# Two-layer network with RWKV scan, dilated attention, convolution and routed experts

A Trainium2 kernel in Tile, and a series of changes to it. Each change is traced through the code, then its result is given.

The kernel runs a float32 network of two layers over 256 tokens of width 1024. Dense products split each operand into a high and a low part, and `mm3` sums three matmuls of these parts in PSUM. `wave` is a generator that handles a share of the heads in four chunks of 64 tokens: it builds the masked products `Z`, inverts a triangular matrix by levels, and carries a state `St` from chunk to chunk. `pump` advances every generator in `chains` by one yield between dense matmuls, so scan, attention and dense work interleave over the engines. Tiles come from tagged pools with fixed slot counts, PSUM has eight banks under tag "b", and the framework derives the semaphores from the tile accesses.

## The inputs

The reference program's inputs, by name, type and shape:

~~~text
x: float32 [1, 256, 1024]
positions: int32 [1, 256]
ln_in_g: float32 [1024]
ln_in_b: float32 [1024]
w_in: float32 [2, 1024, 14112]
conv_w: float32 [2, 3, 1024]
rwkv_mu: float32 [2, 3360]
rwkv_w0: float32 [2, 1024]
rwkv_w2: float32 [2, 64, 1024]
rwkv_a0: float32 [2, 1024]
rwkv_a2: float32 [2, 64, 1024]
rwkv_g2: float32 [2, 160, 1024]
rwkv_v0: float32 [1, 1024]
rwkv_v1: float32 [1, 1024, 32]
rwkv_v2: float32 [1, 32, 1024]
rwkv_k_k: float32 [2, 1024]
rwkv_k_a: float32 [2, 1024]
rwkv_r_k: float32 [2, 16, 64]
rwkv_lnx_g: float32 [2, 1024]
rwkv_lnx_b: float32 [2, 1024]
p_a: float32 [2, 1024, 1024]
p_b: float32 [2, 1024, 1024]
p_c: float32 [2, 512, 1024]
w_o: float32 [2, 1024, 1024]
ln1_g: float32 [2, 1024]
ln1_b: float32 [2, 1024]
w_router: float32 [1024, 16]
router_bias: float32 [16]
w_gate: float32 [2, 16, 1024, 512]
w_up: float32 [2, 16, 1024, 512]
w_down: float32 [2, 16, 512, 1024]
ln2_g: float32 [2, 1024]
ln2_b: float32 [2, 1024]
~~~

## The kernel

This version passes the check below. Parts that the changes do not touch are left out, as marked.

~~~python
import math
import numpy as np
import concourse.bass as bass
import concourse.tile as tile
from concourse import mybir
F32 = mybir.dt.float32
F32R = mybir.dt.float32r
I32 = mybir.dt.int32
AF = mybir.ActivationFunctionType
ALU = mybir.AluOpType
AX = mybir.AxisListType
PSUM = bass.MemoryType.PSUM
D = 1024
S = 256
DEPTH = 2
KC = D // 128
NE = 16
CAP = 64
ALPHA = (2 * DEPTH) ** 0.25
LN_EPS = 1e-5
GN_EPS = 1e-5 * 64
C_DECAY = math.exp(-0.5)
GROUPS = ((128, 1), (512, 4), (2048, 16))
NEG = -1e30
FAR = 10000.0
O_GATE, O_CONV, O_RWKV, O_ATTN = 0, 3072, 6144, 9504
def _cm(v):
    return np.ascontiguousarray(v.reshape(-1, 128).T)
def _constants():
# ... lines 30 to 36 left out
    s = (p % 64)[:, None]
    strict = (s < t[None]).astype(np.float64)
    incl = (s <= t[None]).astype(np.float64)
    out["zmask"] = np.concatenate([incl, strict, strict, incl], axis=1)
    s, t = (p % 32)[:, None], t[None, :32]
    lev = [(s // (2 * m) == t // (2 * m)) & (s % (2 * m) < m) & (t % (2 * m) >= m) for m in (1, 2, 4, 8, 16)]
    out["lev"] = np.concatenate(lev, axis=1).astype(np.float64)
    out["eye32"] = (s == t).astype(np.float64)
    t = np.arange(64)
    out["blk"] = (p[:, None] // 64 == p[None] // 64).astype(np.float64)
    out["tri"] = (p[:, None] < p[None]).astype(np.float64)
    out["ones"] = np.ones((128, 128))
    out["alpha"] = ALPHA * np.eye(128)
    am = []
    for window, d in GROUPS:
        i = (128 + p)[:, None]
        j = np.arange(256)[None]
        ok = (j <= i) & ((i - j) % d == 0) & (i - j <= window)
        am.append(np.where(ok, 0.0, NEG))
    out["amask"] = np.concatenate(am, axis=1)
    out["place"] = np.broadcast_to(t[None] - FAR, (128, 64))
    inv = np.float32(500000.0) ** (-np.arange(0, 16, 2, dtype=np.float32) / np.float32(16))
    out["invf"] = np.broadcast_to(inv.astype(np.float64), (128, 8))
    out["before"] = np.broadcast_to(np.where(np.tril(np.ones((4, 4)), -1), -1e-37, 0.0).reshape(1, 16), (128, 16))
    mixer = ("scanm", "zmask", "lev", "eye32", "blk", "amask")
    off, cols = {}, ([], [])
    for k, v in out.items():
        i = int(k in mixer)
        off[k] = (i, sum(c.shape[1] for c in cols[i]), v.shape[1])
        cols[i].append(v.astype(np.float32))
    return off, [np.ascontiguousarray(np.concatenate(c, axis=1)) for c in cols]
_PCOLS = [("mu_r", 8), ("mu_k", 8), ("mu_v", 8), ("mu_l", 3), ("k_a", 8), ("w0", 8), ("a0", 8), ("v0", 8), ("k_k", 8),
          ("r_k", 8), ("lnx_g", 8), ("lnx_b", 8), ("conv", 24), ("lx_g", 8), ("lx_b", 8), ("l1_g", 8), ("l1_b", 8)]
_POFF = {}
# ... lines 71 to 74 left out
NPC = _n
NDV = _POFF["k_k"]
NPAR = 2 * NPC + KC * NE + NE
STAGES = [(name, j) for stages in ("wave 0", "conv 0123", "wave 1", "attn 0", "wave 2", "attn 1", "wave 3", "p_a 0123", "p_c 0123")
# ... lines 79 to 81 left out
    def wave(j):
        return [("w_in", O_RWKV + i * 1024 + 256 * j, 0) for i in range(3)]
    def attn(hh):
        return [("w_in", O_ATTN + i * 1536 + g * 512 + hh * 256, 1) for g in range(3) for i in range(3)]
    def under(name, j):
        i = 0 if name == "p_a" else 2
        return [("w_in", O_GATE + i * 1024 + 256 * j, 0), (name, 256 * j, 1 if name == "p_c" else 0)]
# ... lines 89 to 100 left out
def _layout(inp):
# ... lines 102 to 126 left out
    def tiles(w, c, rows):
        k = w.shape[0] // 128
        t = w[:, c:c + 256].reshape(k, 128, 256).transpose(1, 0, 2)
        if rows:
            return [t[:, o:o + 4].reshape(128, 1024) for o in range(0, k, 4)]
        return [t[:, :, o:o + 128].reshape(128, 1024) for o in (0, 128)]
    wm, wl = [], []
    for l in range(DEPTH):
        w = f["w_in"][l]
        src = {n: f[n][l] for n in ("w_in", "p_a", "p_b", "p_c", "w_o")}
        wm.append(np.stack([t for n, c, rows in _order() for t in tiles(src[n], c, rows)]))
        lora = np.concatenate([w[:, O_RWKV + 3072:O_RWKV + 3360], f["rwkv_v1"][max(l - 1, 0)]], axis=1)
        wl.append(np.concatenate([lora[:, a:b].reshape(KC, 128, b - a).transpose(1, 0, 2).reshape(128, KC * (b - a))
                                  for a, b in ((0, 128), (128, 208), (208, 320))], axis=1))
    arr["wm"] = np.stack(wm)
    arr["wl"] = np.stack(wl)
    lo = np.zeros((DEPTH, 4, 128, 4, 256), np.float32)
    for l in range(DEPTH):
        for j in range(4):
            c = slice(256 * j, 256 * j + 256)
            lo[l, j, :64, 0] = f["rwkv_w2"][l][:, c]
            lo[l, j, 64:, 0] = f["rwkv_a2"][l][:, c]
            lo[l, j, :80, 1] = f["rwkv_g2"][l][:80, c]
            lo[l, j, :80, 2] = f["rwkv_g2"][l][80:, c]
            lo[l, j, :32, 3] = f["rwkv_v2"][max(l - 1, 0)][:, c]
    arr["lo"] = lo.reshape(DEPTH, 4, 128, 1024)
    we = []
    for n in ("w_gate", "w_up"):
        w = f[n].reshape(DEPTH, NE, 4, 2, 128, 512).transpose(0, 1, 2, 4, 3, 5)
        we.append(w.reshape(DEPTH, NE, 4, 128, 1024))
    w = f["w_down"].reshape(DEPTH, NE, 2, 2, 128, 2, 512).transpose(0, 1, 5, 2, 4, 3, 6)
    we.append(w.reshape(DEPTH, NE, 4, 128, 1024))
    arr["we"] = np.concatenate(we, axis=2)
    arr["norms"] = np.stack([f["ln_in_g"], f["ln_in_b"]] + [f[n][l] for l in range(DEPTH)
                            for n in ("ln1_g", "ln1_b", "ln2_g", "ln2_b")])
    arr["x"] = f["x"].reshape(S, D)
    arr["pos"] = np.ascontiguousarray(f["positions"].reshape(2, 128).T)
    return {k: np.ascontiguousarray(v) for k, v in arr.items()}
N4, N2, NG, NP, NZ, NSM, NSS, AHEAD, AHEAD_E, SPLIT, NM, NT = 30, 18, 10, 2, 1, 16, 2, 5, 34, 2, 14, 17
LAG = (1, 3)
class Net:
    def __init__(self, tc, ap, out, dbg=None):
        self.tc, self.nc, self.ap, self.out, self.dbg = tc, tc.nc, ap, out, dbg
        self.n = 0
    def _t(self, tag, bufs, shape, dt, name, pool=None):
        self.n += 1
        return (pool or self.sb).tile(list(shape), dt, tag=tag, bufs=bufs, name=f"{name}_{self.n}")
    def pair(self, shape, name, dt=F32):
        return [self.t4(shape, name, dt) for _ in range(2)]
    def t4(self, shape, name, dt=F32):
        return self._t("t4", N4, shape, dt, name)
    def t2(self, shape, name, dt=F32):
        return self._t("t2", N2, shape, dt, name, self.wk)
    def tg(self, shape, name, dt=F32):
        return self._t("tg", NG, shape, dt, name)
    def tp(self, shape, name):
        return self._t("tp", NP, shape, F32, name, self.wk)
    def tz(self, shape, name):
        return self._t("tz", NZ, shape, F32, name, self.wk)
    def sm(self, shape, name, dt=F32):
        return self._t("sm", NSM, shape, dt, name)
    def bank(self, name):
        self.n += 1
        return self.ps.tile([128, 512], F32, tag="b", bufs=8, name=f"{name}_{self.n}")
    def show(self, name, ap):
        if self.dbg is not None and name in self.dbg:
            for i in range(2):
                self.nc.sync.dma_start(self.dbg[name][:, i, :], ap[i])
    def c(self, name):
        i, o, w = self.coff[name]
        if i:
            return self.cstm[:, o:o + w]
        return self.cst[:, o - 128:o - 128 + w] if o else self.ident
    def pcol(self, t, l, name, j=0, w=1):
        o = l * (NDV if t is self.dv else NPC) + _POFF[name] + j
        return t[:, o:o + w]
    def rsqrt(self, v, name, tag="sm"):
        nc = self.nc
        n = v.shape[1]
        y = self._t(tag, 4 if tag == "nr" else NSM, [128, n], F32, name + "y")
        t = self.sm([128, n], name + "t")
        nc.vector.tensor_scalar(y.bitcast(I32), v.bitcast(I32), -0.5, 1597463007.0, op0=ALU.mult, op1=ALU.add)
        for _ in range(3):
            nc.vector.tensor_tensor(t, y, y, op=ALU.mult)
            nc.vector.scalar_tensor_tensor(t, t, -0.5, v, op0=ALU.mult, op1=ALU.mult)
            nc.vector.scalar_tensor_tensor(y, t, 1.5, y, op0=ALU.add, op1=ALU.mult)
        return y
    def norm_params(self, i):
        g = self.t4([128, D], "ng")
        b = self.t4([128, D], "nb")
        n = self.ap["norms"]
        self.nc.sync.dma_start(g, n[2 * i:2 * i + 1, :].to_broadcast([128, D]))
        self.nc.sync.dma_start(b, n[2 * i + 1:2 * i + 2, :].to_broadcast([128, D]))
        return g, b
    def norm_scale(self, st):
        nc = self.nc
        mv = self.sm([128, 2, 2], "mv")
        for i in range(2):
            nc.vector.bn_aggr(mv[:, i, :], st[:, i, :, :])
        v = self.sm([128, 2], "v")
        nc.vector.tensor_scalar(v, mv[:, :, 1], LN_EPS, None, op0=ALU.add)
        r = self.rsqrt(v, "ln", "nr")
        nm = self._t("nr", 4, [128, 2], F32, "nm")
        nc.vector.scalar_tensor_tensor(nm, mv[:, :, 0], -1.0, r, op0=ALU.mult, op1=ALU.mult)
        return r, nm
    def to_cm(self, src):
        for pr in range(KC // 2):
            ps = self.bank("tr")
            for cc in range(2):
                for i in range(2):
                    self.nc.tensor.transpose(ps[:, cc * 256 + i * 128:cc * 256 + i * 128 + 128],
                                             src[i][:, (2 * pr + cc) * 128:(2 * pr + cc) * 128 + 128], self.c("ident"))
            yield pr, ps.rearrange("p (c t) -> p c t", c=2)
    def hilo(self, hi, lo, src, eng=None):
        self.nc.scalar.copy(hi, src)
        (eng or self.nc.vector).tensor_tensor(lo, src, hi.bitcast(F32), op=ALU.subtract)
    def load(self, i):
        s, _, parts = self.plan[i]
        if self.mo is not None and not parts and len(self.inmo) < NM and (self.ahead < AHEAD_E or len(self.inmo) * NT <= self.int4 * NM):
            t = self._t("mo", NM, [128, s.shape[1]], F32, "mo", self.mo)
            self.inmo.add(i)
        else:
            t = self.t4([128, s.shape[1]], "raw")
            self.int4 += 1
        self.nc.sync.dma_start(t, s)
        self.loaded[i] = t
    def load_ahead(self, i, n):
        for j in range(i, min(n + self.ahead, len(self.plan))):
            if j not in self.loaded and (j < n + AHEAD or not self.plan[j][2]):
                self.load(j)
# ... lines 257 to 271 left out
    def next_raw(self):
        self.asked += 1
        return self.raw(self.asked - 1)
    def open_pool(self, name):
        p = self.tc.tile_pool(name=name, bufs=1)
        return p, p.__enter__()
    def split_ahead(self, eng=None):
        i = self.asked
        while i < len(self.plan) and not self.plan[i][2]:
            i += 1
        while len(self.pre) <= SPLIT and i + len(self.pre) < len(self.plan) and self.plan[i + len(self.pre)][2]:
            w = self.raw(i + len(self.pre))
            hi = self.t4(w.shape, "wh", F32R)
            lo = self.t4(w.shape, "wl", F32R)
            self.hilo(hi, lo, w, eng)
            self.pre.append((hi, lo))
    def next_parts(self):
        self.split_ahead()
        self.asked += 1
        return self.pre.pop(0)
    def mm3(self, out, lh, ll, rh, rl, first, last):
        nc = self.nc
        nc.tensor.matmul(out, lh, rh, start=first, stop=False)
        nc.tensor.matmul(out, lh, rl, start=False, stop=False)
        nc.tensor.matmul(out, ll, rh, start=False, stop=last)
    def dense_w(self, x, tiles=((0, 128), (0, 128))):
        xh, xl = x
        ps = self.bank("dw")
        for c in range(2):
# ... lines 301 to 305 left out
            k = wh.shape[1]
            for kk in range(k):
                self.mm3(ps[:m, c * 256:c * 256 + 256], wh[:, kk, o:o + m], wl[:, kk, o:o + m],
                         xh[kk // 4][:, kk % 4, :], xl[kk // 4][:, kk % 4, :], kk == 0, kk == k - 1)
                if kk % 4 == 3:
                    self.pump()
        return ps
    def dense_t(self, x):
        xh, xl = x
        ps = [self.bank("dt") for _ in range(2)]
        for hf in range(2):
            wh, wl = self.next_parts()
            for i in range(2):
                t = slice(128 * i, 128 * i + 128)
                for kk in range(4):
                    self.mm3(ps[i][:, 0:256], xh[hf][:, kk, t], xl[hf][:, kk, t], wh[:, kk, :], wl[:, kk, :],
                             hf + kk == 0, hf + kk == 4)
                self.pump()
        return ps
    def pump(self):
        for g in list(self.chains):
            try:
                next(g)
            except StopIteration:
                self.chains.remove(g)
    def drain_attention(self):
        while any(g.__name__ == "attention" for g in self.chains):
            self.pump()
    def drain(self):
        while self.chains:
            self.pump()
    def shift(self, ps, l, mu, j, dst, m=128, nch=2):
        nc = self.nc
        for c in range(nch):
            z = ps[:m, c * 256:c * 256 + 256]
            d = dst[:m, c, :]
            nc.scalar.activation(d, z, AF.Identity, scale=self.pcol(self.dv, l, mu, j + c)[:m])
            nc.vector.scalar_tensor_tensor(d[:, 1:], z[:, 0:255], self.pcol(self.par, l, mu, j + c)[:m], d[:, 1:],
                                           op0=ALU.mult, op1=ALU.add)
    def sig(self, t):
        self.nc.vector.tensor_scalar(t, t, 0.5, 0.5, op0=ALU.mult, op1=ALU.add)
    def wave(self, l, w, r, k, v, lo, lA, lG, lV, vf, yb):
# ... lines 348 to 351 left out
        for j in range(2):
            nc.tensor.matmul(ps[:, j * 256:j * 256 + 256], lo[0:64, 0, j * 128:j * 128 + 128], lA[0:64, :], start=True, stop=True)
        pa = self.bank("pa")
        for j in range(2):
            nc.tensor.matmul(pa[:, j * 256:j * 256 + 256], lo[64:128, 0, j * 128:j * 128 + 128], lA[64:128, :], start=True, stop=True)
        yield
        sg = self.t2([128, 2, 256], "sg")
        av = self.t2([128, 2, 256], "av")
        for j in range(2):
            nc.scalar.activation(sg[:, j, :], ps[:, j * 256:j * 256 + 256], AF.Tanh, bias=self.pcol(self.dv, l, "w0", j0 + j), scale=0.5)
# ... lines 362 to 366 left out
        for j in range(2):
            nc.scalar.activation(av[:, j, :], pa[:, j * 256:j * 256 + 256], AF.Tanh, bias=self.pcol(self.dv, l, "a0", j0 + j), scale=0.5)
        P = self.tp([128, 8, 65], "P")
        nc.gpsimd.memset(P[:, :, 0:1], 1.0)
        nc.scalar.activation(P[:, :, 1:65], cum, AF.Exp, scale=-C_DECAY)
        nc.scalar.activation(cum, cum, AF.Exp, scale=C_DECAY)
        iP = cum
        self.sig(av)
        yield
        if l:
            pv = self.bank("pv")
            for j in range(2):
                nc.tensor.matmul(pv[:, j * 256:j * 256 + 256], lo[0:32, 3, j * 128:j * 128 + 128], lV, start=True, stop=True)
            sv = self.t2([128, 2, 256], "sv")
            for j in range(2):
# ... lines 382 to 388 left out
            yield
        sq = self.t2([128, 2, 256], "sq")
        kk = self.t2([128, 2, 256], "kk")
        for j in range(2):
            nc.vector.tensor_scalar(kk[:, j, :], k[:, j, :], self.pcol(par, l, "k_k", j0 + j), None, op0=ALU.mult)
        nc.scalar.activation(sq, kk, AF.Square)
        f = self.t2([128, 2, 256], "f")
        for j in range(2):
            nc.vector.tensor_scalar(f[:, j, :], av[:, j, :], self.pcol(par, l, "k_a", j0 + j), self.pcol(self.dv, l, "k_a", j0 + j),
                                    op0=ALU.mult, op1=ALU.add)
        nc.vector.tensor_tensor(k, k, f, op=ALU.mult)
        yield
        ar = self.t4([128, 2, 4, 128], "ar")
        bk = self.t4([128, 2, 4, 128], "bk")
        arv = ar.rearrange("p j (c2 par) (sl t) -> p (j c2) (par sl) t", par=2, sl=2)
        bkv = bk.rearrange("p j (c2 par) (sl t) -> p (j c2) (par sl) t", par=2, sl=2)
        Pv = P.rearrange("p (jc par) t -> p jc par t", par=2)
        iPv = iP.rearrange("p (jc par) t -> p jc par t", par=2)
        def ch(t):
            return t.rearrange("p j (c2 par t) -> p (j c2) par t", par=2, t=64)
        nc.vector.tensor_tensor(bkv[:, :, 0:4:3, :], ch(k), iPv, op=ALU.mult)
        nc.vector.scalar_tensor_tensor(arv[:, :, 1:3, :], ch(kk), -1.0, Pv[:, :, :, 0:64], op0=ALU.mult, op1=ALU.mult)
        nc.vector.tensor_tensor(kk, kk, av, op=ALU.mult)
        nc.vector.tensor_tensor(bkv[:, :, 1:3, :], ch(kk), iPv, op=ALU.mult)
        yield
        nc.vector.tensor_tensor(arv[:, :, 0:4:3, :], ch(r), Pv[:, :, :, 1:65], op=ALU.mult)
        PC = self.sm([128, 2, 4], "PC")
        nc.vector.tensor_copy(PC.rearrange("p j c -> p (j c)"), P[:, :, 64])
        nb = self.bank("nb")
        for j in range(2):
            for c in range(4):
                c2, p = divmod(c, 2)
                o = (j * 2 + c2) * 2
                nc.tensor.matmul(nb[64 - 64 * p:128 - 64 * p, o:o + 2], sq[:, j, 64 * c:64 * c + 64], self.c("blk")[:, 0:128:64], start=True, stop=True)
        n2 = self.sm([128, 2, 2, 2], "n2")
        nc.vector.tensor_scalar(n2, nb[:, 0:8].rearrange("p (j c q) -> p q j c", j=2, c=2), 1e-24, None, op0=ALU.max)
        nc.vector.reciprocal(n2, n2)
        tv = self.bank("tv")
        for c2 in range(2):
            for j in range(2):
                nc.tensor.transpose(tv[:, (c2 * 2 + j) * 128:(c2 * 2 + j) * 128 + 128], v[:, j, c2 * 128:c2 * 128 + 128], self.c("ident"))
        yield
        UV = [self.t2([128, 2, 2, 2, 64], f"UV{p}") for p in range(2)]
        for p in range(2):
            h = slice(64 * p, 64 * p + 64)
            nc.scalar.copy(UV[p][h].rearrange("p a b c d -> p (a b c d)"), tv[h, :])
        for j in range(2):
            nc.vector.scalar_tensor_tensor(f[:, j, :], r[:, j, :], self.pcol(par, l, "r_k", j0 + j), k[:, j, :],
                                           op0=ALU.mult, op1=ALU.mult)
        rk = f
        for _ in range(LAG[0]):
            yield
        Z = self.tz([128, 2, 2, 4, 128], "Z")
        zm = self.c("zmask").unsqueeze(1).to_broadcast([128, 2, 256])
        for q in range(2):
            hq = slice(64 * q, 64 * q + 64)
            for j in range(2):
                zb = self.bank("zb")
                for c in range(4):
                    nc.tensor.matmul(zb[:, c * 128:c * 128 + 128], bk[hq, j, c, :], ar[hq, j, c, :], start=True, stop=True)
                nc.vector.tensor_tensor(Z[:, q, j, :, :].rearrange("p (c2 par) t -> p c2 (par t)", par=2),
                                        zb.rearrange("p (c2 t) -> p c2 t", c2=2), zm, op=ALU.mult)
                yield
        XE = self.t2([128, 2, 8, 32], "XE")
        X, E = XE[:, 0], XE[:, 1]
        Zx = Z.rearrange("p q j (c2 par) t -> p (q j c2) (par t)", par=2)
        def strict(u, a, b):
            o = (1 - u) * 128 + u * 64
            return Zx[64 * u + a:64 * u + a + 32, :, o + b:o + b + 32]
        TF = self.t2([128, 8, 64], "TF")
        nv = n2.rearrange("p q j c -> p (q j c)")
        def scaled(d, u, a, b):
            h = slice(64 * u + a, 64 * u + a + 32)
            nc.vector.tensor_tensor(d[h], strict(u, a, b), nv[h].unsqueeze(2).to_broadcast([32, 8, 32]), op=ALU.mult)
        for u in range(2):
            for a in (0, 32):
                scaled(X, u, a, a)
        yield
        bkT = self.t4([128, 2, 4, 128], "bkT")
        for j in range(2):
            tb = self.bank("tb")
            for c in range(4):
                nc.tensor.transpose(tb[:, c * 128:c * 128 + 128], bk[:, j, c, :], self.c("ident"))
            nc.scalar.copy(bkT[:, j, :, :].rearrange("p c t -> p (c t)"), tb)
        AV = []
        for p in range(2):
            h = slice(64 * p, 64 * p + 64)
            pb = self.bank("pb")
            for q in range(2):
                for j in range(2):
                    for c2 in range(2):
                        o = ((q * 2 + j) * 2 + c2) * 64
                        nc.tensor.matmul(pb[:, o:o + 64], Z[h, q, j, 2 * c2 + p, :], UV[p][h, c2, j, q, :], start=True, stop=True)
            t = self.t2([128, 2, 2, 2, 64], f"AV{p}")
            nc.scalar.copy(t.rearrange("p a b c d -> p (a b c d)"), pb)
            AV.append(t)
        yield
        TT = self.t2([128, 2, 8, 32], "TT")
        T, Tt = TT[:, 0], TT[:, 1]
        WW = self.t2([128, 2, 8, 32], "W")
        lev = self.c("lev")
        def bc(a):
            return a.unsqueeze(1).to_broadcast([128, 8, 32])
        def flat(a):
            return a.rearrange("p i t -> p (i t)")
        def prod(lhs, rhs, name):
            b = self.bank(name)
            for i in range(8):
                for h in range(4):
                    hs = slice(32 * h, 32 * h + 32)
                    nc.tensor.matmul(b[hs, i * 32:i * 32 + 32], lhs[hs, i, :], rhs[hs, i, :], start=True, stop=True, tile_position=(32 * h, 32 * h))
            return b[:, 0:256].rearrange("p (i t) -> p i t", t=32)
        for u in range(2):
            nc.gpsimd.memset(TF[64 * u + 32:64 * u + 64, :, 0:32], 0.0)
            scaled(TF[:, :, 32:64], u, 0, 32)
        nc.vector.tensor_tensor(Tt, X, bc(lev[:, 0:32]), op=ALU.mult)
        nc.vector.tensor_tensor(Tt, Tt, bc(self.c("eye32")), op=ALU.add)
        nc.vector.transpose(flat(T), flat(Tt))
        yield
        for lv in range(1, 5):
            W = WW[:, lv % 2]
            nc.vector.tensor_tensor(E, X, bc(lev[:, 32 * lv:32 * lv + 32]), op=ALU.mult)
            b = prod(E, T, "mw")
            yield
            nc.scalar.copy(W, b)
            yield
            b = prod(Tt, W, "m")
            yield
            nc.vector.tensor_tensor(T, T, b, op=ALU.add)
            if lv < 4:
                nc.vector.transpose(flat(Tt), flat(T))
            yield
        nc.vector.transpose(flat(Tt), flat(T))
        b = self.bank("mw")
        bv = b[:, 0:256].rearrange("p (i t) -> p i t", t=32)
        for i in range(8):
            for u in range(2):
                h, g = slice(64 * u, 64 * u + 32), slice(64 * u + 32, 64 * u + 64)
                nc.tensor.matmul(bv[g, i, :], TF[h, i, 32:64], T[h, i, :], start=True, stop=True, tile_position=(64 * u, 64 * u + 32))
        yield
        W = WW[:, 1]
        for u in range(2):
            h, g = slice(64 * u, 64 * u + 32), slice(64 * u + 32, 64 * u + 64)
            nc.scalar.copy(W[g], bv[g])
            nc.vector.tensor_copy(TF[h, :, 0:32], Tt[h])
            nc.vector.tensor_copy(TF[g, :, 32:64], Tt[g])
        yield
        b = self.bank("mt")
        bv = b[:, 0:256].rearrange("p (i t) -> p i t", t=32)
        for i in range(8):
            for u in range(2):
                h, g = slice(64 * u, 64 * u + 32), slice(64 * u + 32, 64 * u + 64)
                nc.tensor.matmul(bv[h, i, :], W[g, i, :], Tt[g, i, :], start=True, stop=True, tile_position=(64 * u + 32, 64 * u))
        yield
        for u in range(2):
            h = slice(64 * u, 64 * u + 32)
            nc.vector.tensor_copy(TF[h, :, 32:64], bv[h])
        yield
        Ttv = TF.rearrange("p (q j c2) t -> p q j c2 t", q=2, j=2)
        y = self.t2([128, 2, 2, 2, 64], "y")
        St = None
        for c in range(4):
            c2, p = divmod(c, 2)
            u = 1 - p
            us, vs = slice(64 * u, 64 * u + 64), slice(64 * p, 64 * p + 64)
            GY = AV[p][:, :, :, c2, :]
            if c:
                for q in range(2):
                    hq = slice(64 * q, 64 * q + 64)
                    gb = self.bank("gb")
                    for j in range(2):
                        nc.tensor.matmul(gb[:, j * 64:j * 64 + 64], ar[hq, j, c, :], St[hq, j, :], start=True, stop=True)
                    nc.vector.tensor_tensor(GY[:, q, :, :], gb[:, 0:128].rearrange("p (j t) -> p j t", j=2), GY[:, q, :, :], op=ALU.add)
                yield
            ub = self.bank("ub")
            for j in range(2):
                for q in range(2):
                    o = (j * 2 + q) * 64
                    nc.tensor.matmul(ub[us, o:o + 64], Ttv[us, q, j, c2, :], GY[us, q, j, :], start=True, stop=True)
            nc.vector.tensor_tensor(UV[p][us, c2], ub[us, 0:256].rearrange("p (j q t) -> p j q t", j=2, q=2),
                                    n2[us, :, :, c2].rearrange("p q j -> p j q").unsqueeze(3).to_broadcast([64, 2, 2, 64]), op=ALU.mult)
            yield
            if c < 3:
                sb = self.bank("sb")
                for j in range(2):
                    for q in range(2):
                        nc.tensor.matmul(sb[64 * q:64 * q + 64, j * 64:j * 64 + 64], bkT[:, j, c, 64 * q:64 * q + 64],
                                         UV[p][:, c2, j, q, :], start=True, stop=True)
            yb_ = self.bank("yb")
            for q in range(2):
                for j in range(2):
                    o = (q * 2 + j) * 64
                    nc.tensor.matmul(yb_[vs, o:o + 64], Z[us, q, j, c, 64 * p:64 * p + 64], UV[p][us, c2, j, q, :], start=True, stop=True)
            if c < 3:
                sbv = sb[:, 0:128].rearrange("p (j t) -> p j t", j=2)
                dec = PC[:, :, c].unsqueeze(2).to_broadcast([128, 2, 64])
                Sn = self._t("ss", NSS, [128, 2, 64], F32, "S", self.wk)
                if St is None:
                    nc.vector.tensor_tensor(Sn, sbv, dec, op=ALU.mult)
                else:
                    nc.vector.tensor_tensor(Sn, sbv, St, op=ALU.add)
                    nc.vector.tensor_tensor(Sn, Sn, dec, op=ALU.mult)
                St = Sn
            nc.vector.tensor_tensor(y[vs, c2].rearrange("p j q t -> p q j t"), yb_[vs, 0:256].rearrange("p (q j t) -> p q j t", q=2, j=2),
                                    GY[vs], op=ALU.add)
            yield
        y8 = y.rearrange("p a b c t -> p (a b c) t")
        sm = self.sm([128, 8], "gs")
        nc.vector.tensor_reduce(sm, y8, axis=AX.X, op=ALU.add)
        nc.vector.tensor_scalar(sm, sm, -1.0 / 64, None, op0=ALU.mult)
        nc.vector.tensor_tensor(y8, y8, sm.unsqueeze(2).to_broadcast([128, 8, 64]), op=ALU.add)
        y2 = self.t2([128, 8, 64], "y2")
        nc.scalar.activation(y2, y8, AF.Square)
        yield
        va = self.sm([128, 8], "va")
        nc.vector.tensor_reduce(va, y2, axis=AX.X, op=ALU.add)
        nc.vector.tensor_scalar(va, va, 1.0 / 64, GN_EPS, op0=ALU.mult, op1=ALU.add)
        rs = self.rsqrt(va, "gn")
        nc.vector.tensor_tensor(y8, y8, rs.unsqueeze(2).to_broadcast([128, 8, 64]), op=ALU.mult)
        for _ in range(LAG[1]):
            yield
        bb = self.bank("bb")
        nc.tensor.matmul(bb, self.c("blk"), rk.rearrange("p j t -> p (j t)"), start=True, stop=True)
        yt = self.bank("yt")
        for j in range(2):
            for c2 in range(2):
                nc.tensor.transpose(yt[:, j * 256 + c2 * 128:j * 256 + c2 * 128 + 128], y[:, c2, j, :, :].rearrange("p q t -> p (q t)"),
                                    self.c("ident"))
        gb = self.bank("gg")
        for j in range(2):
            for i in range(2):
                nc.tensor.matmul(gb[:, j * 256:j * 256 + 256], lo[0:80, 1 + i, j * 128:j * 128 + 128], lG[:, i, :], start=(i == 0), stop=(i == 1))
        yield
        yc = self.t2([128, 2, 256], "yc")
# ... lines 623 to 628 left out
        nc.vector.tensor_tensor(yc, yc, bo, op=ALU.add)
        nc.vector.tensor_tensor(yb[w // 2][:, j0 % 4:j0 % 4 + 2, :], gb.rearrange("p (j t) -> p j t", j=2), yc, op=ALU.mult)
        yield
    def router_tables(self):
        nc = self.nc
        self.gw, self.gsum = [], []
        for l in range(DEPTH):
            gw = self.const.tile([128, KC, NE], F32, name=f"gw{l}")
            bw = self.tg([128, KC, NE], "bw")
            for t, n in ((gw, "l1_g"), (bw, "l1_b")):
                nc.vector.scalar_tensor_tensor(t, self.rw.rearrange("p (k e) -> p k e", e=NE), -1.0,
                                               self.pcol(self.par, l, n, 0, 8).unsqueeze(2).to_broadcast([128, KC, NE]),
                                               op0=ALU.mult, op1=ALU.mult)
            ks = self.sm([128, 2, NE], "ks")
            for i, t in enumerate((gw, bw)):
                nc.vector.tensor_reduce(ks[:, i, :], t.rearrange("p k e -> p e k"), axis=AX.X, op=ALU.add)
            b = self.bank("gs")
            nc.tensor.matmul(b[:, 0:2 * NE], self.c("ones"), ks.rearrange("p i e -> p (i e)"), start=True, stop=True)
            gsum = self.const.tile([128, 2, NE], F32, name=f"gsum{l}")
            nc.vector.tensor_copy(gsum, b[:, 0:2 * NE].rearrange("p (i e) -> p i e", i=2))
            self.gw.append(gw)
            self.gsum.append(gsum)
    def rope_tables(self):
        nc = self.nc
        pf = self.sm([128, 2], "pf")
        nc.vector.tensor_copy(pf, self.pos)
        a = self.sm([128, 2, 8], "ang")
        nc.vector.tensor_tensor(a, self.c("invf").unsqueeze(1).to_broadcast([128, 2, 8]), pf.unsqueeze(2).to_broadcast([128, 2, 8]), op=ALU.mult)
        m = self.sm([128, 2, 8], "m")
        nc.vector.tensor_scalar(m, a, 1.0 / (2 * math.pi), 12582912.0, op0=ALU.mult, op1=ALU.add)
        nc.vector.tensor_scalar(m, m, -12582912.0, None, op0=ALU.add)
        c1 = 6.28125
        c2 = float(np.float32(np.round((2 * math.pi - c1) * 2 ** 20) / 2 ** 20))
        c3 = float(np.float32(2 * math.pi - c1 - c2))
        for cc in (c1, c2, c3):
            nc.vector.scalar_tensor_tensor(a, m, -cc, a, op0=ALU.mult, op1=ALU.add)
        nc.vector.tensor_scalar(a, a, 3.1415925, -3.1415925, op0=ALU.min, op1=ALU.max)
        self.sin = self.const.tile([128, 2, 8], F32, name="sin")
        self.nsin = self.const.tile([128, 2, 8], F32, name="nsin")
        self.cos = self.const.tile([128, 2, 16], F32, name="cos")
# ... lines 669 to 674 left out
    def attention(self, hh, g, q, k, v, st, yc):
        nc = self.nc
        T = []
        for t, name in ((q, "qT"), (k, "kT")):
            tv = t.rearrange("p i (h e) -> p i h e", e=64)
            tmp = self.t2([128, 2, 4, 16], "rt")
            nc.vector.tensor_tensor(tmp[:, :, :, 0:8], tv[:, :, :, 8:16], self.nsin.unsqueeze(2).to_broadcast([128, 2, 4, 8]), op=ALU.mult)
            nc.vector.tensor_tensor(tmp[:, :, :, 8:16], tv[:, :, :, 0:8], self.sin.unsqueeze(2).to_broadcast([128, 2, 4, 8]), op=ALU.mult)
            nc.vector.tensor_tensor(tv[:, :, :, 0:16], tv[:, :, :, 0:16], self.cos.unsqueeze(2).to_broadcast([128, 2, 4, 16]), op=ALU.mult)
            nc.vector.tensor_tensor(tv[:, :, :, 0:16], tv[:, :, :, 0:16], tmp, op=ALU.add)
            yield
# ... lines 686 to 689 left out
            x = self.t2([128, 2, 256], name)
            nc.scalar.copy(x.rearrange("p a b -> p (a b)"), b)
            T.append(x)
            yield
        qT, kT = T
        s0 = self.t2([128, 2, 2, 128], "s0")
        s1 = self.t4([128, 2, 2, 256], "s1")
        mx = self.sm([128, 2, 2, 2], "mx")
        am = self.c("amask")
        for qb in range(2):
            nk = 128 * (qb + 1)
            s = (s0, s1)[qb]
            for e in range(2):
                he = slice(64 * e, 64 * e + 64)
                b = self.bank("sc")
                for hp in range(2):
                    nc.tensor.matmul(b[:, hp * nk:hp * nk + nk], qT[he, hp, qb * 128:qb * 128 + 128], kT[he, hp, 0:nk], start=True, stop=True)
                o = g * 256 + 128 - qb * 128
                nc.vector.tensor_tensor(s[:, e, :, :], b[:, 0:2 * nk].rearrange("p (h t) -> p h t", h=2),
                                        am[:, o:o + nk].unsqueeze(1).to_broadcast([128, 2, nk]), op=ALU.add)
            yield
            nc.vector.tensor_reduce(mx[:, qb].rearrange("p hp e -> p e hp"), s, axis=AX.X, op=ALU.max)
# ... lines 712 to 723 left out
        for qb in range(2):
            s = (s0, s1)[qb]
            for kb in range(qb + 1):
# ... lines 727 to 734 left out
                else:
                    nc.scalar.copy(t.rearrange("p a b -> p (a b)"), b)
                pts.append(t)
                yield
# ... lines 739 to 746 left out
        def bc(a):
            return a.unsqueeze(2).to_broadcast([128, 8, 64])
# ... lines 749 to 863 left out
        def two(ps):
            return ps.rearrange("p (c t) -> p c t", c=2)
        def gate():
            ps = self.dense_w(x)
            t = self.tg([128, 2, 256], "gate")
            nc.scalar.activation(t, two(ps), AF.Tanh, scale=0.5)
            return t
        def under(t, ps, m):
            nc.vector.scalar_tensor_tensor(t, t, 1.0, two(ps), op0=ALU.add, op1=ALU.mult)
            if m is not None:
                nc.vector.tensor_tensor(t, m, t, op=ALU.add)
            return t
# ... lines 876 to 959 left out
    def moe(self, l, u, r, nm, lg):
# ... lines 961 to 971 left out
        def s16(n):
            return self.sm([128, 2, NE], n)
        def s2(n):
            return self.sm([128, 2], n)
        def b16(a):
            return a.unsqueeze(2).to_broadcast([128, 2, NE])
        V = nc.vector
# ... lines 979 to 989 left out
        def before(a, n, name):
            d = self._t("sq", 2, [128, n, 4, 4], F32, name)
            V.tensor_tensor(d, a.unsqueeze(2).to_broadcast([128, n, 4, 4]), a.unsqueeze(3).to_broadcast([128, n, 4, 4]), op=ALU.subtract)
            d16 = d.rearrange("p n a b -> p n (a b)")
            V.tensor_tensor(d16, d16, self.c("before").unsqueeze(1).to_broadcast([128, n, 16]), op=ALU.is_gt)
            c = self.sm([128, n, 4], name)
            V.tensor_reduce(c, d, axis=AX.X, op=ALU.add)
            return c
# ... lines 998 to 1015 left out
        def places(g):
            o = self.tg([128, 2, 4, 64], "O", F32R)
            e = slice(4 * g, 4 * g + 4)
            for i in range(2):
                V.tensor_tensor(o[:, i], io, rr[:, i, e].unsqueeze(2).to_broadcast([128, 4, 64]), op=ALU.is_equal)
            return o
# ... lines 1022 to 1048 left out
        for p in range(NE // 2):
            if p % 2 == 0:
                O = nxt
# ... lines 1052 to 1128 left out
        def stats():
            for i in range(2):
                for hf in range(2):
                    V.bn_stats(st[:, i, hf, :], acc[i][hf])
# ... lines 1133 to 1139 left out
        return acc, self.norm_scale(st)
    def rest(self, l, u, over, us, uc, bufs, half):
        nc = self.nc
        us = [[t.bitcast(F32) for t in part] for part in us]
# ... lines 1144 to 1154 left out
            def part(w, k):
                t = bufs[self.turn]
                self.turn = 1 - self.turn
                nc.sync.dma_start(t, self.ap["we"][l, bass.ds(e, 1), w].rearrange("a p n -> p (a n)"))
                return t.rearrange("p (k n) -> p k n", k=k)
# ... lines 1160 to 1184 left out
    def build(self, serial=False, layers=DEPTH):
# ... lines 1186 to 1188 left out
        with tc.tile_pool(name="const", bufs=1) as self.const, tc.tile_pool(name="sb", bufs=1) as self.sb, \
                tc.tile_pool(name="ps", bufs=1, space=PSUM) as self.ps:
# ... lines 1191 to 1194 left out
            self.ident = self.const.tile([128, 128], F32, name="ident")
            nc.sync.dma_start(self.ident, ap["cst"][:, 0:128])
            self.par = self.const.tile([128, NPAR], F32, name="par")
            nc.sync.dma_start(self.par, ap["par"])
            self.pos = self.const.tile([128, 2], I32, name="pos")
            nc.sync.dma_start(self.pos, ap["pos"])
            self.cst = self.const.tile([128, cst[0].shape[1] - 128], F32, name="cst")
# ... lines 1202 to 1218 left out
            self.dv = self.const.tile([128, DEPTH * NDV], F32, name="dv")
# ... lines 1220 to 1232 left out
            self.hsave = nc.dram_tensor("hsave", (DEPTH, 2, 128, D), F32).ap()
            self.ovd = nc.dram_tensor("ovd", (NE, 128, 2), F32).ap()
            vf = nc.dram_tensor("vfirst", (128, KC, S), F32).ap()
# ... lines 1236 to 1249 left out
_IN = ["x", "pos", "cst", "cstm", "par", "wm", "wl", "lo", "we", "norms"]
def kernel(**inputs):
    import concourse.bacc as bacc
    from concourse.bass_utils import run_bass_kernel_spmd
    arr = _layout(inputs)
    nc = bacc.Bacc("TRN2", target_bir_lowering=False, num_devices=1)
    aps = {n: nc.dram_tensor(f"in_{n}", arr[n].shape, mybir.dt.from_np(arr[n].dtype), kind="ExternalInput").ap() for n in _IN}
    out = nc.dram_tensor("out_h", (S, D), F32, kind="ExternalOutput").ap()
    with tile.TileContext(nc) as tc:
        Net(tc, aps, out).build()
    r = run_bass_kernel_spmd(nc, [{f"in_{n}": arr[n] for n in _IN}], core_ids=[0])
    return r.results[0]["out_h"].reshape(1, S, D)
~~~

## The check

Each version is built for the chip and then run in the instruction-level simulator with its race detector on. The run must end, and the outputs must be finite and agree with the reference within bounds. A version can fail by a data race (a PSUM bank conflict among them), a semaphore race, a deadlock, NaN or inf, wrong values, a read of memory that it has not written, or a refusal by the build. The simulator fills memory that was never written with NaN and refuses most reads of bytes that still belong to an earlier tile. Tile gives a tile its slot at its first write; tiles of one tag take their slots in the order in which the code first writes them, while other ready work may be reordered; a deadlock over slots is found when the kernel is built.

## Change 1, to the kernel above

This one passes the check and is taken as given; a later change starts from it.

~~~diff
--- before.py
+++ after.py
@@ -582,7 +582,7 @@
             if c < 3:
                 sbv = sb[:, 0:128].rearrange("p (j t) -> p j t", j=2)
                 dec = PC[:, :, c].unsqueeze(2).to_broadcast([128, 2, 64])
-                Sn = self._t("ss", NSS, [128, 2, 64], F32, "S", self.wk)
+                Sn = self._t("ss", NSS, [128, 2, 64], F32, "S")
                 if St is None:
                     nc.vector.tensor_tensor(Sn, sbv, dec, op=ALU.mult)
                 else:
~~~

## Change 2, on top of change 1

~~~diff
--- before.py
+++ after.py
@@ -412,8 +412,9 @@
         nc.vector.tensor_tensor(bkv[:, :, 1:3, :], ch(kk), iPv, op=ALU.mult)
         yield
         nc.vector.tensor_tensor(arv[:, :, 0:4:3, :], ch(r), Pv[:, :, :, 1:65], op=ALU.mult)
-        PC = self.sm([128, 2, 4], "PC")
-        nc.vector.tensor_copy(PC.rearrange("p j c -> p (j c)"), P[:, :, 64])
+        PC = self.sm([128, 2, 4, 2], "PC")
+        nc.vector.tensor_tensor(PC.rearrange("p j c q -> p (j c) q"), P[:, :, 64:65].to_broadcast([128, 8, 2]),
+                                self.c("blk")[:, 0:128:64].unsqueeze(1).to_broadcast([128, 8, 2]), op=ALU.mult)
         nb = self.bank("nb")
         for j in range(2):
             for c in range(4):
@@ -432,6 +433,7 @@
         for p in range(2):
             h = slice(64 * p, 64 * p + 64)
             nc.scalar.copy(UV[p][h].rearrange("p a b c d -> p (a b c d)"), tv[h, :])
+            nc.gpsimd.memset(UV[p][64 - 64 * p:128 - 64 * p], 0.0)
         for j in range(2):
             nc.vector.scalar_tensor_tensor(f[:, j, :], r[:, j, :], self.pcol(par, l, "r_k", j0 + j), k[:, j, :],
                                            op0=ALU.mult, op1=ALU.mult)
@@ -470,18 +472,6 @@
             for c in range(4):
                 nc.tensor.transpose(tb[:, c * 128:c * 128 + 128], bk[:, j, c, :], self.c("ident"))
             nc.scalar.copy(bkT[:, j, :, :].rearrange("p c t -> p (c t)"), tb)
-        AV = []
-        for p in range(2):
-            h = slice(64 * p, 64 * p + 64)
-            pb = self.bank("pb")
-            for q in range(2):
-                for j in range(2):
-                    for c2 in range(2):
-                        o = ((q * 2 + j) * 2 + c2) * 64
-                        nc.tensor.matmul(pb[:, o:o + 64], Z[h, q, j, 2 * c2 + p, :], UV[p][h, c2, j, q, :], start=True, stop=True)
-            t = self.t2([128, 2, 2, 2, 64], f"AV{p}")
-            nc.scalar.copy(t.rearrange("p a b c d -> p (a b c d)"), pb)
-            AV.append(t)
         yield
         TT = self.t2([128, 2, 8, 32], "TT")
         T, Tt = TT[:, 0], TT[:, 1]
@@ -500,7 +490,6 @@
             return b[:, 0:256].rearrange("p (i t) -> p i t", t=32)
         for u in range(2):
             nc.gpsimd.memset(TF[64 * u + 32:64 * u + 64, :, 0:32], 0.0)
-            scaled(TF[:, :, 32:64], u, 0, 32)
         nc.vector.tensor_tensor(Tt, X, bc(lev[:, 0:32]), op=ALU.mult)
         nc.vector.tensor_tensor(Tt, Tt, bc(self.c("eye32")), op=ALU.add)
         nc.vector.transpose(flat(T), flat(Tt))
@@ -524,7 +513,7 @@
         for i in range(8):
             for u in range(2):
                 h, g = slice(64 * u, 64 * u + 32), slice(64 * u + 32, 64 * u + 64)
-                nc.tensor.matmul(bv[g, i, :], TF[h, i, 32:64], T[h, i, :], start=True, stop=True, tile_position=(64 * u, 64 * u + 32))
+                nc.tensor.matmul(bv[g, i, :], strict(u, 0, 32)[:, i, :], T[h, i, :], start=True, stop=True, tile_position=(64 * u, 64 * u + 32))
         yield
         W = WW[:, 1]
         for u in range(2):
@@ -551,20 +540,21 @@
             c2, p = divmod(c, 2)
             u = 1 - p
             us, vs = slice(64 * u, 64 * u + 64), slice(64 * p, 64 * p + 64)
-            GY = AV[p][:, :, :, c2, :]
-            if c:
+            gb = self.bank("gb")
+            for j in range(2):
                 for q in range(2):
-                    hq = slice(64 * q, 64 * q + 64)
-                    gb = self.bank("gb")
-                    for j in range(2):
-                        nc.tensor.matmul(gb[:, j * 64:j * 64 + 64], ar[hq, j, c, :], St[hq, j, :], start=True, stop=True)
-                    nc.vector.tensor_tensor(GY[:, q, :, :], gb[:, 0:128].rearrange("p (j t) -> p j t", j=2), GY[:, q, :, :], op=ALU.add)
-                yield
+                    o = slice((j * 2 + q) * 64, (j * 2 + q) * 64 + 64)
+                    nc.tensor.matmul(gb[us, o], Z[:, q, j, c, us], UV[p][:, c2, j, q, :], start=True, stop=(c == 0))
+                    if c:
+                        nc.tensor.matmul(gb[us, o], ar[:, j, c, us], St[:, j, q, :], start=False, stop=True)
+            G = self.t2([128, 2, 2, 64], "G")
+            nc.vector.tensor_copy(G[us].rearrange("p j q t -> p (j q t)"), gb[us, 0:256])
+            yield
             ub = self.bank("ub")
             for j in range(2):
                 for q in range(2):
                     o = (j * 2 + q) * 64
-                    nc.tensor.matmul(ub[us, o:o + 64], Ttv[us, q, j, c2, :], GY[us, q, j, :], start=True, stop=True)
+                    nc.tensor.matmul(ub[us, o:o + 64], Ttv[us, q, j, c2, :], G[us, j, q, :], start=True, stop=True)
             nc.vector.tensor_tensor(UV[p][us, c2], ub[us, 0:256].rearrange("p (j q t) -> p j q t", j=2, q=2),
                                     n2[us, :, :, c2].rearrange("p q j -> p j q").unsqueeze(3).to_broadcast([64, 2, 2, 64]), op=ALU.mult)
             yield
@@ -575,22 +565,23 @@
                         nc.tensor.matmul(sb[64 * q:64 * q + 64, j * 64:j * 64 + 64], bkT[:, j, c, 64 * q:64 * q + 64],
                                          UV[p][:, c2, j, q, :], start=True, stop=True)
             yb_ = self.bank("yb")
-            for q in range(2):
-                for j in range(2):
-                    o = (q * 2 + j) * 64
-                    nc.tensor.matmul(yb_[vs, o:o + 64], Z[us, q, j, c, 64 * p:64 * p + 64], UV[p][us, c2, j, q, :], start=True, stop=True)
+            for j in range(2):
+                for q in range(2):
+                    o = slice((j * 2 + q) * 64, (j * 2 + q) * 64 + 64)
+                    if c:
+                        nc.tensor.matmul(yb_[vs, o], ar[:, j, c, vs], St[:, j, q, :], start=True, stop=False)
+                    nc.tensor.matmul(yb_[vs, o], Z[:, q, j, c, vs], UV[p][:, c2, j, q, :], start=(c == 0), stop=True)
             if c < 3:
-                sbv = sb[:, 0:128].rearrange("p (j t) -> p j t", j=2)
-                dec = PC[:, :, c].unsqueeze(2).to_broadcast([128, 2, 64])
-                Sn = self._t("ss", NSS, [128, 2, 64], F32, "S")
+                sbv = sb[:, 0:128].rearrange("p (j t) -> p j t", j=2).unsqueeze(2).to_broadcast([128, 2, 2, 64])
+                dec = PC[:, :, c].unsqueeze(3).to_broadcast([128, 2, 2, 64])
+                Sn = self._t("ss", NSS, [128, 2, 2, 64], F32, "S", self.wk)
                 if St is None:
                     nc.vector.tensor_tensor(Sn, sbv, dec, op=ALU.mult)
                 else:
                     nc.vector.tensor_tensor(Sn, sbv, St, op=ALU.add)
                     nc.vector.tensor_tensor(Sn, Sn, dec, op=ALU.mult)
                 St = Sn
-            nc.vector.tensor_tensor(y[vs, c2].rearrange("p j q t -> p q j t"), yb_[vs, 0:256].rearrange("p (q j t) -> p q j t", q=2, j=2),
-                                    GY[vs], op=ALU.add)
+            nc.scalar.copy(y[vs, c2].rearrange("p j q t -> p (j q t)"), yb_[vs, 0:256])
             yield
         y8 = y.rearrange("p a b c t -> p (a b c) t")
         sm = self.sm([128, 8], "gs")
~~~

The change drops `AV`, accumulates its products in `gb` and `yb_`, splits `St` and `PC` by head over all partitions, and feeds a matmul from `strict(u, 0, 32)` instead of `TF`. Two things are to be checked: whether that operand carries every factor the inverse needs, and whether `UV[p]` and `St` are zero wherever a full-partition contraction must add nothing.

`scaled` writes `strict(u, a, b)` times `nv`, which is `n2`, the reciprocal of the squared key norm for each partition. The diagonal blocks still pass through it into `X`, so `T` and `Tt` invert normalised blocks. The off-diagonal block now enters its matmul as `strict(u, 0, 32)[:, i, :]`, straight from `Zx`, without `nv`.

No later line supplies the factor. `bv[g]` is copied to `W[g]`, multiplied by `Tt[g, i, :]` and copied to `TF[h, :, 32:64]`. The `n2` in the write of `UV[p][us, c2]` scales the finished row and belongs to another key. Every term that this block carries from the first 32 positions is therefore off by that key's squared norm, and positions 32 to 63 of every chunk get finite but wrong values.

The zeros are in place. The memset clears the half of `UV[p]` that the copy from `tv` leaves, and both branches for `Sn` end in a product with `dec`, which `self.c("blk")[:, 0:128:64]` makes zero off the head.

Verdict: it gives wrong values.

Result: the version gave wrong values.

~~~text
output 0 (1, 256, 1024): relative error 6.987e-01 (under 2e-2 is asked for); farthest at (0, 254, 323): -0.8731736540794373 for 2.327714681625366
~~~

## Change 3, to the kernel above

~~~diff
--- before.py
+++ after.py
@@ -412,8 +412,9 @@
         nc.vector.tensor_tensor(bkv[:, :, 1:3, :], ch(kk), iPv, op=ALU.mult)
         yield
         nc.vector.tensor_tensor(arv[:, :, 0:4:3, :], ch(r), Pv[:, :, :, 1:65], op=ALU.mult)
-        PC = self.sm([128, 2, 4], "PC")
-        nc.vector.tensor_copy(PC.rearrange("p j c -> p (j c)"), P[:, :, 64])
+        PC = self.sm([128, 2, 4, 2], "PC")
+        nc.vector.tensor_tensor(PC.rearrange("p j c q -> p (j c) q"), P[:, :, 64:65].to_broadcast([128, 8, 2]),
+                                self.c("blk")[:, 0:128:64].unsqueeze(1).to_broadcast([128, 8, 2]), op=ALU.mult)
         nb = self.bank("nb")
         for j in range(2):
             for c in range(4):
@@ -432,6 +433,7 @@
         for p in range(2):
             h = slice(64 * p, 64 * p + 64)
             nc.scalar.copy(UV[p][h].rearrange("p a b c d -> p (a b c d)"), tv[h, :])
+            nc.gpsimd.memset(UV[p][64 - 64 * p:128 - 64 * p], 0.0)
         for j in range(2):
             nc.vector.scalar_tensor_tensor(f[:, j, :], r[:, j, :], self.pcol(par, l, "r_k", j0 + j), k[:, j, :],
                                            op0=ALU.mult, op1=ALU.mult)
@@ -470,18 +472,6 @@
             for c in range(4):
                 nc.tensor.transpose(tb[:, c * 128:c * 128 + 128], bk[:, j, c, :], self.c("ident"))
             nc.scalar.copy(bkT[:, j, :, :].rearrange("p c t -> p (c t)"), tb)
-        AV = []
-        for p in range(2):
-            h = slice(64 * p, 64 * p + 64)
-            pb = self.bank("pb")
-            for q in range(2):
-                for j in range(2):
-                    for c2 in range(2):
-                        o = ((q * 2 + j) * 2 + c2) * 64
-                        nc.tensor.matmul(pb[:, o:o + 64], Z[h, q, j, 2 * c2 + p, :], UV[p][h, c2, j, q, :], start=True, stop=True)
-            t = self.t2([128, 2, 2, 2, 64], f"AV{p}")
-            nc.scalar.copy(t.rearrange("p a b c d -> p (a b c d)"), pb)
-            AV.append(t)
         yield
         TT = self.t2([128, 2, 8, 32], "TT")
         T, Tt = TT[:, 0], TT[:, 1]
@@ -551,20 +541,21 @@
             c2, p = divmod(c, 2)
             u = 1 - p
             us, vs = slice(64 * u, 64 * u + 64), slice(64 * p, 64 * p + 64)
-            GY = AV[p][:, :, :, c2, :]
-            if c:
+            gb = self.bank("gb")
+            for j in range(2):
                 for q in range(2):
-                    hq = slice(64 * q, 64 * q + 64)
-                    gb = self.bank("gb")
-                    for j in range(2):
-                        nc.tensor.matmul(gb[:, j * 64:j * 64 + 64], ar[hq, j, c, :], St[hq, j, :], start=True, stop=True)
-                    nc.vector.tensor_tensor(GY[:, q, :, :], gb[:, 0:128].rearrange("p (j t) -> p j t", j=2), GY[:, q, :, :], op=ALU.add)
-                yield
+                    o = slice((j * 2 + q) * 64, (j * 2 + q) * 64 + 64)
+                    nc.tensor.matmul(gb[us, o], Z[:, q, j, c, us], UV[p][:, c2, j, q, :], start=True, stop=(c == 0))
+                    if c:
+                        nc.tensor.matmul(gb[us, o], ar[:, j, c, us], St[:, j, q, :], start=False, stop=True)
+            G = self.t2([128, 2, 2, 64], "G")
+            nc.vector.tensor_copy(G[us].rearrange("p j q t -> p (j q t)"), gb[us, 0:256])
+            yield
             ub = self.bank("ub")
             for j in range(2):
                 for q in range(2):
                     o = (j * 2 + q) * 64
-                    nc.tensor.matmul(ub[us, o:o + 64], Ttv[us, q, j, c2, :], GY[us, q, j, :], start=True, stop=True)
+                    nc.tensor.matmul(ub[us, o:o + 64], Ttv[us, q, j, c2, :], G[us, j, q, :], start=True, stop=True)
             nc.vector.tensor_tensor(UV[p][us, c2], ub[us, 0:256].rearrange("p (j q t) -> p j q t", j=2, q=2),
                                     n2[us, :, :, c2].rearrange("p q j -> p j q").unsqueeze(3).to_broadcast([64, 2, 2, 64]), op=ALU.mult)
             yield
@@ -575,22 +566,23 @@
                         nc.tensor.matmul(sb[64 * q:64 * q + 64, j * 64:j * 64 + 64], bkT[:, j, c, 64 * q:64 * q + 64],
                                          UV[p][:, c2, j, q, :], start=True, stop=True)
             yb_ = self.bank("yb")
-            for q in range(2):
-                for j in range(2):
-                    o = (q * 2 + j) * 64
-                    nc.tensor.matmul(yb_[vs, o:o + 64], Z[us, q, j, c, 64 * p:64 * p + 64], UV[p][us, c2, j, q, :], start=True, stop=True)
+            for j in range(2):
+                for q in range(2):
+                    o = slice((j * 2 + q) * 64, (j * 2 + q) * 64 + 64)
+                    if c:
+                        nc.tensor.matmul(yb_[vs, o], ar[:, j, c, vs], St[:, j, q, :], start=True, stop=False)
+                    nc.tensor.matmul(yb_[vs, o], Z[:, q, j, c, vs], UV[p][:, c2, j, q, :], start=(c == 0), stop=True)
             if c < 3:
-                sbv = sb[:, 0:128].rearrange("p (j t) -> p j t", j=2)
-                dec = PC[:, :, c].unsqueeze(2).to_broadcast([128, 2, 64])
-                Sn = self._t("ss", NSS, [128, 2, 64], F32, "S", self.wk)
+                sbv = sb[:, 0:128].rearrange("p (j t) -> p j t", j=2).unsqueeze(2).to_broadcast([128, 2, 2, 64])
+                dec = PC[:, :, c].unsqueeze(3).to_broadcast([128, 2, 2, 64])
+                Sn = self._t("ss", NSS, [128, 2, 2, 64], F32, "S", self.wk)
                 if St is None:
                     nc.vector.tensor_tensor(Sn, sbv, dec, op=ALU.mult)
                 else:
                     nc.vector.tensor_tensor(Sn, sbv, St, op=ALU.add)
                     nc.vector.tensor_tensor(Sn, Sn, dec, op=ALU.mult)
                 St = Sn
-            nc.vector.tensor_tensor(y[vs, c2].rearrange("p j q t -> p q j t"), yb_[vs, 0:256].rearrange("p (q j t) -> p q j t", q=2, j=2),
-                                    GY[vs], op=ALU.add)
+            nc.scalar.copy(y[vs, c2].rearrange("p j q t -> p (j q t)"), yb_[vs, 0:256])
             yield
         y8 = y.rearrange("p a b c t -> p (a b c) t")
         sm = self.sm([128, 8], "gs")
~~~

The change drops `AV`, accumulates its products with the state terms in `gb` and `yb_`, and contracts over all partitions with zeroed halves of `UV[p]` and a head-masked `St`. Two things are to be checked: whether `UV[p]` and `St` are zero wherever a contraction must add nothing, and whether each `start=False` matmul adds to its own group's partial sum.

`UV[0]` gets values in partitions 0–63 from `tv` and zeros in 64–127 from the memset; `UV[1]` is the mirror image. In step `c` the `gb` matmul reads `UV[p][:, c2]` before `UV[p][us, c2]` is written, and each step has its own pair of `p` and `c2`, so rows `us` are still zero there. `sb` and `yb_` read afterwards, when those rows belong in the sum. Column `q` of `self.c("blk")[:, 0:128:64]` is one only on partitions 64q to 64q+63, and both branches for `Sn` end with a product by `dec`, so `St[:, j, q, :]` is zero on the other head.

For each `j` and `q` the two matmuls on one 64-column range stand together, `start=True` first. By the PSUM page of the Trainium skill, that one sets the bits of its columns, so the `start=False` one adds. The next group's start clears bits, not data, after this group is complete. At `c == 0` each range gets a single matmul, with start set. All contract over 128 partitions, hence in one row tile.

Verdict: it passes the check.

Result: the version passed the check.

## Change 4, on top of change 3

~~~diff
--- before.py
+++ after.py
@@ -412,9 +412,8 @@
         nc.vector.tensor_tensor(bkv[:, :, 1:3, :], ch(kk), iPv, op=ALU.mult)
         yield
         nc.vector.tensor_tensor(arv[:, :, 0:4:3, :], ch(r), Pv[:, :, :, 1:65], op=ALU.mult)
-        PC = self.sm([128, 2, 4, 2], "PC")
-        nc.vector.tensor_tensor(PC.rearrange("p j c q -> p (j c) q"), P[:, :, 64:65].to_broadcast([128, 8, 2]),
-                                self.c("blk")[:, 0:128:64].unsqueeze(1).to_broadcast([128, 8, 2]), op=ALU.mult)
+        PC = self.sm([128, 2, 4], "PC")
+        nc.vector.tensor_copy(PC.rearrange("p j c -> p (j c)"), P[:, :, 64])
         nb = self.bank("nb")
         for j in range(2):
             for c in range(4):
@@ -433,7 +432,6 @@
         for p in range(2):
             h = slice(64 * p, 64 * p + 64)
             nc.scalar.copy(UV[p][h].rearrange("p a b c d -> p (a b c d)"), tv[h, :])
-            nc.gpsimd.memset(UV[p][64 - 64 * p:128 - 64 * p], 0.0)
         for j in range(2):
             nc.vector.scalar_tensor_tensor(f[:, j, :], r[:, j, :], self.pcol(par, l, "r_k", j0 + j), k[:, j, :],
                                            op0=ALU.mult, op1=ALU.mult)
@@ -545,9 +543,9 @@
             for j in range(2):
                 for q in range(2):
                     o = slice((j * 2 + q) * 64, (j * 2 + q) * 64 + 64)
-                    nc.tensor.matmul(gb[us, o], Z[:, q, j, c, us], UV[p][:, c2, j, q, :], start=True, stop=(c == 0))
+                    nc.tensor.matmul(gb[us, o], Z[vs, q, j, c, us], UV[p][vs, c2, j, q, :], start=True, stop=(c == 0))
                     if c:
-                        nc.tensor.matmul(gb[us, o], ar[:, j, c, us], St[:, j, q, :], start=False, stop=True)
+                        nc.tensor.matmul(gb[us, o], ar[64 * q:64 * q + 64, j, c, us], St[64 * q:64 * q + 64, j, :], start=False, stop=True)
             G = self.t2([128, 2, 2, 64], "G")
             nc.vector.tensor_copy(G[us].rearrange("p j q t -> p (j q t)"), gb[us, 0:256])
             yield
@@ -570,12 +568,12 @@
                 for q in range(2):
                     o = slice((j * 2 + q) * 64, (j * 2 + q) * 64 + 64)
                     if c:
-                        nc.tensor.matmul(yb_[vs, o], ar[:, j, c, vs], St[:, j, q, :], start=True, stop=False)
+                        nc.tensor.matmul(yb_[vs, o], ar[64 * q:64 * q + 64, j, c, vs], St[64 * q:64 * q + 64, j, :], start=True, stop=False)
                     nc.tensor.matmul(yb_[vs, o], Z[:, q, j, c, vs], UV[p][:, c2, j, q, :], start=(c == 0), stop=True)
             if c < 3:
-                sbv = sb[:, 0:128].rearrange("p (j t) -> p j t", j=2).unsqueeze(2).to_broadcast([128, 2, 2, 64])
-                dec = PC[:, :, c].unsqueeze(3).to_broadcast([128, 2, 2, 64])
-                Sn = self._t("ss", NSS, [128, 2, 2, 64], F32, "S", self.wk)
+                sbv = sb[:, 0:128].rearrange("p (j t) -> p j t", j=2)
+                dec = PC[:, :, c].unsqueeze(2).to_broadcast([128, 2, 64])
+                Sn = self._t("ss", NSS, [128, 2, 64], F32, "S", self.wk)
                 if St is None:
                     nc.vector.tensor_tensor(Sn, sbv, dec, op=ALU.mult)
                 else:
~~~

The change removes the memset of `UV[p]` and the head mask in `PC` and `St`, and narrows the `gb` and state matmuls to 64-partition operands. Two things are to be checked: whether matmuls whose operands start at different partitions may write the same columns of `gb` and `yb_` as issued, and whether every row of `UV[p]` is written before it is read.

In step c = 1, `p` is 1, so `vs` is partitions 64–127 and `us` is 0–63. For j = 0, q = 0 the first `gb` matmul takes `Z[vs, q, j, c, us]` and `UV[p][vs, c2, j, q, :]`, which start at partition 64. The second takes `ar[64 * q:64 * q + 64, j, c, us]` and `St`, which start at partition 0. Both write `gb[us, o]`, the same 64 partitions and 64 columns.

With 64 contraction rows and 64 output partitions these are two row tiles of one 64×64 tiling. The PSUM page of the Trainium skill states that different row tiles cannot access one bank at the same time, that software must order them, and that four or more columns raise a collision error. Both are PE instructions and no wait on the first stands before the second, so they race in `gb`. At c = 0 the second matmul is not issued, and `yb_` comes later in the step.

Rows of `UV[p]` are sound: `gb` reads only `vs`, filled from `tv`, and `UV[p][us, c2]` is written before `sb` and `yb_` read all rows.

Verdict: it fails with a data race.

Result: the version failed with a data race.

~~~text
PsumBankConflict: PSUM bank conflict (core 0): PE WRITE(gb_212_1630) and the earlier PE WRITE(gb_212_1630) both use PSUM bank 5, partitions 0-31, and nothing orders them: the earlier instruction is PE instruction #1035 and engine PE is only synchronized with PE instructions through #1018. PSUM collision: two Tensor Engine matmuls from different row tiles (stationary operands at SBUF partitions 64 and 0, tiling mode 64x64) write the same PSUM bank quadrant (partitions 0-63 and 0-63) without ordering. The PE array runs different row tiles of one tiling mode concurrently; on trn2 this is NRT error 1004 (PSUM_COLLISION) at 4 or more fp32 columns per matmul and silently wrong sums at 1-2 columns. Order the two with a semaphore wait, or put them on different banks. (neuron-cc's scheduler fences such pairs, in a pass concourse does not run; Tile serializes the accesses to each PSUM bank.)
[cut]
~~~
